# A change to a kernel

A Trainium2 kernel in Tile for eight cores. Each change is traced through the code before it is run; then its result is given, and at the end why.

## The inputs

From the reference program:

~~~python
D_MODEL = 2048
BATCH = 1
SEQ = 256
DEPTH = 1
ATT_WIDTH = D_MODEL // 2
ATT_HEAD_DIM = 64
ATT_HEADS = ATT_WIDTH // ATT_HEAD_DIM
ATT_KV_HEADS = 4
ATT_KV_WIDTH = ATT_KV_HEADS * ATT_HEAD_DIM
WINDOW = 128
ATT_BLOCK = 128
ML_WIDTH = D_MODEL // 2
ML_HEADS = 4
ML_HEAD_DIM = ML_WIDTH // ML_HEADS
ML_CHUNK = 64
CONV_WIDTH = 4
F_BIAS_LO = 3.0
F_BIAS_HI = 6.0
N_BRANCHES = 2
PEER_HEADS = 8
N_KEYS = 128
N_EXPERTS = N_KEYS * N_KEYS
PEER_KEY_DIM = 128
PEER_TOPK_HALF = 16
PEER_TOPK = 16
PEER_TOKEN_BLOCK = 128
EPS = 1e-6
NEG_INF = -1e30
IN_SIZES = (ATT_WIDTH, ATT_KV_WIDTH, ATT_KV_WIDTH,
            ML_WIDTH, ML_WIDTH, ML_WIDTH, ML_WIDTH, ML_HEADS, ML_HEADS,
            N_BRANCHES * D_MODEL)
IN_WIDTH = sum(IN_SIZES)
F_OFFSET = ATT_WIDTH + 2 * ATT_KV_WIDTH + 4 * ML_WIDTH + ML_HEADS
kernel_name = "hybrid_swa_mlstm_peer_block"
_drawn_inputs = setup_float32
def setup_float32(seed: int = 0) -> dict:
    key = jax.random.key(0)
    ks = jax.random.split(key, 20)
    f32 = jnp.float32
    def nrm(k, shape, scale):
        return jax.random.normal(k, shape, f32) * scale
    Dp = DEPTH
    b_in = nrm(ks[3], (Dp, IN_WIDTH), 0.02)
    b_in = b_in.at[:, F_OFFSET:F_OFFSET + ML_HEADS].add(jnp.linspace(F_BIAS_LO, F_BIAS_HI, ML_HEADS))
    return {
        "x": nrm(ks[0], (BATCH, SEQ, D_MODEL), 1.0),
        "norm_mix_g": 1.0 + nrm(ks[1], (Dp, D_MODEL), 0.02),
        "w_in": nrm(ks[2], (Dp, D_MODEL, IN_WIDTH), D_MODEL ** -0.5),
        "b_in": b_in,
        "conv_w": nrm(ks[4], (Dp, CONV_WIDTH, 2 * ML_WIDTH), CONV_WIDTH ** -0.5),
        "conv_b": nrm(ks[5], (Dp, 2 * ML_WIDTH), 0.02),
        "q_norm_g": 1.0 + nrm(ks[6], (Dp, ATT_HEAD_DIM), 0.02),
        "k_norm_g": 1.0 + nrm(ks[7], (Dp, ATT_HEAD_DIM), 0.02),
        "sinks": nrm(ks[8], (Dp, ATT_HEADS), 0.5),
        "ml_norm_g": 1.0 + nrm(ks[9], (Dp, ML_WIDTH), 0.02),
        "w_proj_att": nrm(ks[10], (Dp, ATT_WIDTH, D_MODEL), ATT_WIDTH ** -0.5),
        "w_proj_ml": nrm(ks[11], (Dp, ML_WIDTH, D_MODEL), ML_WIDTH ** -0.5),
        "w_out": nrm(ks[12], (Dp, D_MODEL, D_MODEL), D_MODEL ** -0.5),
        "norm_ffn_g": 1.0 + nrm(ks[13], (Dp, D_MODEL), 0.02),
        "w_peer_q": nrm(ks[14], (Dp, D_MODEL, PEER_HEADS * 2 * PEER_KEY_DIM), D_MODEL ** -0.5),
        "peer_keys": nrm(ks[15], (Dp, PEER_HEADS, 2, N_KEYS, PEER_KEY_DIM), PEER_KEY_DIM ** -0.5),
        "peer_u": nrm(ks[16], (Dp, N_EXPERTS, D_MODEL), D_MODEL ** -0.5),
        "peer_v": nrm(ks[17], (Dp, N_EXPERTS, D_MODEL), PEER_HEADS ** -0.5),
    }
def setup_float32(seed=0):
    import zlib
    import numpy as np
    out = dict(_drawn_inputs(seed))
    spreads = {}
    factors = {'norm_mix_g': 2.693,
     'conv_b': 36.402,
     'q_norm_g': 6.733,
     'k_norm_g': 6.597,
     'sinks': 143.628,
     'ml_norm_g': 15.082,
     'norm_ffn_g': 13.741}
    for name, (base, spread) in spreads.items():
        noise = np.random.default_rng([zlib.crc32(name.encode()), seed]).standard_normal(out[name].shape)
        drawn = base * np.exp(spread * noise) if base else spread * noise
        out[name] = __import__('jax').numpy.asarray(drawn.astype(out[name].dtype))
    for name, factor in factors.items():
        out[name] = (out[name] * factor).astype(out[name].dtype)
    return out
def setup_inputs():
    return {k: jnp.asarray(v).astype(jnp.bfloat16) for k, v in setup_float32(0).items()}
~~~

## The kernel

This version passes the check below. Parts that the changes do not touch are left out, as marked.

~~~python
import numpy as np
import concourse.bass as bass
import concourse.tile as tile
from concourse import mybir
from concourse.libnrt import get_dma_mask_from_physical
from concourse.replica_groups import get_cc_xor_peer_info
F32 = mybir.dt.float32
F16 = mybir.dt.float16
BF = mybir.dt.bfloat16
U32 = mybir.dt.uint32
A = mybir.AluOpType
ACT = mybir.ActivationFunctionType
AX = mybir.AxisListType
EIGHT = ("core_a", "core_b", "hbm")
GROUPS = [list(range(8))]
# ... lines 16 to 30 left out
def kernel(tc: tile.TileContext, ins: dict, outs: list) -> None:
    nc = tc.nc
    V, S, G, T, D = nc.vector, nc.scalar, nc.gpsimd, nc.tensor, nc.sync
    out = outs[0]
    x = ins["x"][0]
    w_in = ins["w_in"][0]
    b_in = ins["b_in"]
    pid = D.partition_id()
    head = pid // 2
    S_pid = S.partition_id()
    S_head = S_pid // 2
# ... lines 42 to 47 stand in the diff
        sel_np[c, c // 2] = 1.0
        sel_np[c, 4 + c // 2] = 1.0
        half_np[c, c % 2] = 1.0
    tab_d = nc.inline_tensor(np.concatenate([sel_np, half_np], axis=1), name="core_tab")
    ET = mybir.EngineType
    with (
        tc.sbuf_pool(name="keep", bufs=1) as kp,
        tc.psum_pool(name="pm", bufs=4) as pm,
        tc.psum_pool(name="pt", bufs=2) as pt,
        tc.psum_pool(name="pu", bufs=2) as pu,
    ):
        def sb(shape, dt, name, tag=None):
            return kp.tile(shape, dt, name=name, tag=tag or name)
        def bank(name):
            return pm.tile([128, 512], F32, name=name, tag="bank")
        identb = sb([128, 128], BF, "identb")
        V.memset(identb[:], 1.0)
        G.affine_select(out=identb[:], in_=identb[:], pattern=[[-1, 128]], compare_op=A.is_equal,
# ... lines 66 to 78 left out
        pcol = sb([128, 12], F32, "pcol")
        lcol = sb([128, 8], F32, "lcol")
# ... lines 81 to 85 left out
        def se(shape, dt, name, tag=None):
            return ep.tile(shape, dt, name=name, tag=tag or name)
        def after(inst, gate):
            if gate is not None:
                tc.add_manual_dep(inst.ins, gate.ins.name,
                                  mybir.DependencyInfo(mybir.DependencyClass.Sync, mybir.DependencyReason.DATA),
                                  reason="paced load")
        def wload(dst, c0, n, q=D, a=0, b=16):
            return q.dma_start(out=dst, in_=w_in[a * 128:b * 128, bass.ds(c0, n)].rearrange("(k p) c -> p k c", p=128))
        def u_load(e, gate=None):
            after(D.dma_start(out=uT[e][:].rearrange("p k f -> p (k f)"),
                              in_=ins["peer_u"][0, e * 128:(e + 1) * 128, :]), gate)
        def u_flip(e, act_only=False, halves=(0, 1)):
            for hf in halves:
                ps = (pu if hf == 0 else pm).tile([128, 8, 128], BF, name="ups", tag="up" if hf == 0 else "bank")
                for k in range(8):
                    g_ = T.transpose(ps[:, k, :], uT[e][:, hf * 8 + k, :], identb[:])
                if hf == 0 and not act_only:
                    V.tensor_copy(uT[e][:, 0:8, :], ps[:])
                else:
                    S.copy(uT[e][:, hf * 8:(hf + 1) * 8, :], ps[:])
            return g_
        ms = tc.manual_schedule(engines={ET.PE, ET.Activation, ET.SP, ET.DVE})
        ms.__enter__()
        ms_pool = tc.manual_schedule(engines={ET.Pool})
        ms_pool.__enter__()
        xTr = se([128, 16, 256], BF, "xTr", "x_e1")
        for a, b in ((0, 12), (12, 16)):
            D.dma_start_transpose(out=xTr[:, a:b, :], in_=x[:, a * 128:b * 128])
# ... lines 115 to 118 left out
        cw = ins["conv_w"][0]
        def rows(q, dst, src):
            q.dma_start(out=dst, in_=src.rearrange("(k p) -> k p", p=128))
        rows(S, grow[:], ins["norm_mix_g"][0])
        for m in range(2):
            S.dma_start(out=prow[m * 4:4 + m * 4, :], in_=cw[:, bass.ds(m * 128 + S_qk, 128)])
# ... lines 125 to 138 stand in the diff
        G.dma_start(out=tab[:], in_=tab_d[bass.ds(G_pid, 1), :].partition_broadcast(128))
        sel = tab[:, 0:8]
        hsel = tab[:, 8:10]
# ... lines 142 to 152 stand in the diff
        inv_d = se([128, 512], BF, "inv_d")
        V.memset(inv_d[:], 1.0 / 2048.0)
        epsc = se([128, 1], F32, "epsc")
        V.memset(epsc[:], EPS)
        warm = pu.tile([128, 512], F32, name="warm", tag="up")
        for _ in range(11):
            T.matmul(warm[:], lhsT=inv_d[:, 0:128], rhs=inv_d[:], start=True, stop=True)
        def columns(dst, src, n):
            pps = pt.tile([128, n], BF, name="pps", tag="tp")
            T.transpose(pps[:], src[:], identb[0:n, 0:n])
            V.tensor_copy(dst[:], pps[:])
        gcol = se([128, 16], F32, "gcol")
        pss = bank("pss")
        for a, b, e in ((0, 1, V), (1, 2, S), (2, 5, V), (5, 7, S), (7, 10, V), (10, 12, S), (12, 14, V), (14, 15, S), (15, 16, V)):
            if e is V:
                V.tensor_tensor(out=xsq[:, a:b, :], in0=xTr[:, a:b, :], in1=xTr[:, a:b, :], op=A.mult)
            else:
                S.activation(xsq[:, a:b, :], xTr[:, a:b, :], ACT.Square)
            for k in range(a, b):
                T.matmul(pss[:, 0:256], lhsT=inv_d[:, 0:128], rhs=xsq[:, k, :], start=k == 0, stop=k == 15)
                if k == 8:
                    gps_ = pt.tile([128, 16], BF, name="pps", tag="tp")
                    T.transpose(gps_[:], grow[:], identb[0:16, 0:16])
                    pps_ = pt.tile([128, 12], BF, name="pps", tag="tp")
                    T.transpose(pps_[:], prow[:], identb[0:12, 0:12])
        V.tensor_copy(gcol[:], gps_[:])
        V.tensor_copy(pcol[:], pps_[:])
        rbx = se([128, 256], F32, "rbx")
        S.activation(rbx[:], pss[:, 0:256], ACT.Abs_reciprocal_sqrt, bias=epsc[:])
        xT = se([128, 16, 256], F16, "xT")
        xr = se([128, 9, 256], F32, "xr", "w_e")
        nx = 0
        for k in range(16):
            if k % 2 == 1 or k == 8:
                (G if k in (3, 7, 11, 15) else V).tensor_tensor(out=xr[:, nx, :], in0=xTr[:, k, :], in1=rbx[:], op=A.mult)
                S.activation(xT[:, k, :], xr[:, nx, :], ACT.Copy, scale=gcol[:, k:k + 1])
                nx += 1
# ... lines 190 to 201 stand in the diff
        diag = se([128, 8, 128], F16, "diag")
        for i in range(8):
            (G if i < 4 else V).tensor_scalar(out=diag[:, i, :], in0=identb[:], scalar1=pcol[:, i:i + 1], scalar2=None, op0=A.mult)
        ones1 = se([128, 128], BF, "ones1")
        V.memset(ones1[:], 1.0)
        qkps = [bank("qkps") for m in range(2)]
        qk_mms = []
        for k in range(16):
# ... lines 210 to 217 stand in the diff
        identf = sb([128, 128], F32, "identf")
        for t_ in (identh, identf):
            G.memset(t_[:], 1.0)
            G.affine_select(out=t_[:], in_=t_[:], pattern=[[-1, 128]], compare_op=A.is_equal,
                            fill=0.0, base=0, channel_multiplier=1)
        trih = sb([128, 256], F16, "trih")
        G.memset(trih[:], 1.0)
        G.affine_select(out=trih[:, 0:128], in_=trih[:, 0:128], pattern=[[1, 128]], compare_op=A.is_ge,
                        fill=0.0, base=0, channel_multiplier=-1)
        ntrih = sb([128, 256], F16, "ntrih")
        V.tensor_scalar(out=ntrih[:], in0=trih[:], scalar1=-1.0, scalar2=None, op0=A.mult)
        ninf = sb([128, 1], F32, "ninf")
        G.memset(ninf[:], -3e38)
        mbig = sb([128, 256], F32, "mbig")
        G.memset(mbig[:], 0.0)
        G.affine_select(out=mbig[:, 0:128], in_=mbig[:, 0:128], pattern=[[1, 128]], compare_op=A.is_ge,
                        fill=1e30, base=0, channel_multiplier=-1)
        wg0 = se([128, 16, 256], BF, "wg0", "w_b")
# ... lines 236 to 242 stand in the diff
        rr3 = se([128, 2, 3], F32, "rr3")
        gqs = se([128, 64], F32, "gqs")
        gks = se([128, 64], F32, "gks")
        ift = se([128, 2, 8], F32, "ift")
        snk = se([128, 2], F32, "snk")
# ... lines 248 to 250 left out
        atps, atqs = {}, {}
        def att_mm2(t, a, b):
            if a > 0:
                atps[t] = bank("atps")
            else:
                atqs[t] = pu.tile([128, 512], F32, name="atqs", tag="up")
            ps = atps[t] if a > 0 else atqs[t]
# ... lines 258 to 267 stand in the diff
        def att_sq(t):
            S.activation(sq3[:, t, 0:128], atqs[t][:, 0:128], ACT.Square, scale=0.125)
        def att_rms(t):
            V.tensor_reduce(out=ss3[:, t, :], in_=sq3[:, t, :].rearrange("p (h d) -> p h d", d=64), axis=AX.X, op=A.add)
# ... lines 272 to 282 stand in the diff
        ifh = se([128, 2, 2], F16, "ifh")
        def split16(dst, src):
            V.tensor_copy(dst[:, 0, :], src)
            V.tensor_tensor(out=dst[:, 1, :], in0=src, in1=dst[:, 0, :], op=A.subtract)
        att_proj(0)
        pc = pu.tile([128, 512], F32, name="cvps", tag="up")
        for m in range(2):
# ... lines 290 to 298 stand in the diff
        S.activation(nf[:], nf[:], ACT.Ln, bias=1.0)
        split16(ifh, iff[:, :, 0])
        V.tensor_scalar(out=gqs[:], in0=gqk[:, 0, :], scalar1=0.125, scalar2=None, op0=A.mult)
# ... lines 302 to 331 stand in the diff
        mattn = sb([128, 2, 256], BF, "mattn")
        G.memset(mattn[:], 0.0)
        for h in range(2):
            G.affine_select(out=mattn[:, h, 0:128], in_=mattn[:, h, 0:128], pattern=[[1, 128]],
                            compare_op=A.is_gt, fill=NEG, base=0, channel_multiplier=-1)
            G.affine_select(out=mattn[:, h, 128:256], in_=mattn[:, h, 128:256], pattern=[[-1, 128]],
                            compare_op=A.is_ge, fill=NEG, base=0, channel_multiplier=1)
        onesh = sb([128, 128], F16, "onesh")
        G.memset(onesh[:], 1.0)
        onesb = sb([128, 128], BF, "onesb")
        G.memset(onesb[:], 1.0)
        onesf = sb([128, 128], F32, "onesf")
        G.memset(onesf[:], 1.0)
        iota2 = sb([128, 128, 2], F16, "iota2")
        G.iota(iota2[:], pattern=[[1, 128], [0, 2]], base=0, channel_multiplier=0,
               allow_small_or_imprecise_dtypes=True)
        iota16 = sb([128, 16], F16, "iota16")
        G.iota(iota16[:], pattern=[[1, 16]], base=0, channel_multiplier=0,
               allow_small_or_imprecise_dtypes=True)
        phalf = sb([128, 8], F32, "phalf")
        G.memset(phalf[:], -0.5)
        ms_pool.__exit__(None, None, None)
        rows(D, lrow[0:1, :], b_in[0, bass.ds(4608 + pid * 128, 128)])
        rows(D, lrow[1:3, :], b_in[0, bass.ds(5640 + pid * 256, 256)])
# ... lines 356 to 385 stand in the diff
        atmp = se([128, 2, 128], F32, "atmp")
        for t in range(2):
            V.scalar_tensor_tensor(out=atmp[:, t, :], in0=pF[:, t * 128:128 + t * 128], scalar=1.0, in1=identf[:],
                                   op0=A.mult, op1=A.mult, accum_out=acol[:, t:t + 1])
        Dm = se([128, 384], F32, "Dm")
        V.scalar_tensor_tensor(out=Dm[:, 0:256], in0=cb[:], scalar=acol[:, 0:1], in1=mbig[:], op0=A.subtract, op1=A.max)
# ... lines 392 to 402 stand in the diff
        att_sq(0)
        S.activation(em[:], em[:], ACT.Exp, scale=-1.0)
        att_rms(0)
        Sc = se([128, 384], F16, "Sc")
        V.scalar_tensor_tensor(out=Sc[:], in0=pS[:, 0:384], scalar=1.0 / 16.0, in1=Dm[:], op0=A.mult, op1=A.mult)
        att_mm2(1, 0, 128)
        att_sq(1)
        att_qk(0)
# ... lines 411 to 418 stand in the diff
        S.activation(rr3[:, 1, :], rr3[:, 1, :], ACT.Exp, scale=-0.5)
        nsnk = se([128, 2], F32, "nsnk")
# ... lines 421 to 431 stand in the diff
        T.matmul(pD[:, 256:512], lhsT=onesb[:], rhs=sqn[:, 0:256], start=True, stop=False)
        T.matmul(pD[:, 256:512], lhsT=onesb[:], rhs=sqn[:, 256:512], start=False, stop=True)
        hn = se([128, 256], F32, "hn")
        hn2 = se([128, 256], F32, "hn2")
        dd = se([128, 256], F32, "dd")
        R = se([128, 256], F32, "R")
        so = se([128, 256], F32, "so")
# ... lines 439 to 441 left out
        for t in range(2):
            ps = pt.tile([128, 3, 128], F16, name="qkt", tag="tp")
            T.transpose(ps[:, 0, :], qd[:, t, :], identh[:])
            for h in range(2):
                T.transpose(ps[:, 1 + h, :], kd[:, t, h, :], identh[:])
# ... lines 447 to 467 stand in the diff
            nk = 128 if t == 0 else 256
            mo = 128 if t == 0 else 0
            ps = scp[t] = bank("sps")
            for h in range(2):
                o_ = ps[:, h * nk:(h + 1) * nk]
                T.matmul(o_, lhsT=identb[:], rhs=mattn[:, h, mo:256], start=True, stop=False)
                T.matmul(o_, lhsT=qT[:, t * 128:(t + 1) * 128],
                         rhs=kT[:, h, 0:nk], start=False, stop=True)
        def att_max(t):
# ... lines 477 to 482 left out
            V.tensor_tensor(out=es[:], in0=snk[:], in1=mx[:], op=A.add)
        def att_exp(t):
# ... lines 485 to 488 left out
            for h in range(2):
                S.activation(pe_[:, h, 0:nk], ps[:, h * nk:(h + 1) * nk], ACT.Exp, bias=mx[:, h:h + 1], accum_out=z[:, h:h + 1])
            S.activation(es[:], es[:], ACT.Exp)
        def att_norm(t):
            nk = 128 if t == 0 else 256
            z = zs[t]
            V.tensor_tensor(out=z[:], in0=z[:], in1=ess[t][:], op=A.add)
# ... lines 496 to 498 left out
        def att_out(t):
            nkt = 1 + t
            pT_ps = pt.tile([128, 4, 128], F16, name="pT_ps", tag="tp")
            pT = se([128, 4, 128], F16, f"pT{t}")
            for h in range(2):
                for j in range(nkt):
                    T.transpose(pT_ps[:, h * nkt + j, :], pn[t][:, h, j * 128:(j + 1) * 128], identh[:])
            V.tensor_copy(pT[:, 0:2 * nkt, :], pT_ps[:, 0:2 * nkt, :])
            return pT
        def att_av(t, pT):
# ... lines 509 to 523 stand in the diff
        att_exp(0)
        V.tensor_scalar(out=hn[:], in0=pN[:, 0:256], scalar1=hsel[:, 0:1], scalar2=None, op0=A.mult)
# ... lines 526 to 538 stand in the diff
        S.copy(send1[:, 0, :], pav[:, 0:256])
        V.scalar_tensor_tensor(out=send1[:, 1, :], in0=hn2[:], scalar=lcol[:, 5:6], in1=R[:], op0=A.mult, op1=A.mult)
        with nc.allow_low_precision(reason="a sum with one nonzero term"):
            V.tensor_reduce(out=fold[:], in_=identb[:].rearrange("p (r q) -> p q r", r=8), axis=AX.X, op=A.add)
        V.tensor_scalar(out=owner[:], in0=hsel, scalar1=tab[:, 3:4], scalar2=None, op0=A.mult)
        gbh = se([128, 4], F32, "gbh")
        V.tensor_scalar(out=gbh[:], in0=lcol[:, 1:5], scalar1=0.5, scalar2=None, op0=A.mult)
# ... lines 546 to 550 left out
        V.tensor_scalar(out=sd[:], in0=r1[:], scalar1=1.0, scalar2=None, op0=A.add)
        V.reciprocal(sd[:], sd[:])
        V.tensor_tensor(out=scol[:], in0=sd[:], in1=r1[:], op=A.mult)
        V.tensor_scalar(out=sbc[:], in0=rbx[:], scalar1=1.0, scalar2=None, op0=A.add)
        V.reciprocal(sbc[:], sbc[:])
        V.tensor_tensor(out=sbc[:], in0=sbc[:], in1=rbx[:], op=A.mult)
        e1 = se([128, 8, 2, 256], F16, "e1", "x_e1")
        with tc.collective(replica_groups=GROUPS, shared_outs=[e1[:]], sems=1) as cc:
# ... lines 559 to 565 stand in the diff
        def gate_tanh(j, src):
# ... lines 567 to 575 stand in the diff
        ns = [0, 0, 0]
        def merge(m):
            c_ = slice(m * 256, (m + 1) * 256)
            pA = bank("pA")
            pM = bank("pM")
            for k in range(8):
                T.matmul(pA[:, 0:256], lhsT=wpa[:, k, m * 128:(m + 1) * 128], rhs=e1[:, k, 0, :], start=k == 0, stop=k == 7)
            V.scalar_tensor_tensor(out=mg1[:, c_], in0=gt[:, m, :], scalar=1.0, in1=pA[:, 0:256], op0=A.add, op1=A.mult)
            for k in range(8):
                g_ = T.matmul(pM[:, 0:256], lhsT=wpm[:, k, m * 128:(m + 1) * 128], rhs=e1[:, k, 1, :], start=k == 0, stop=k == 7)
            V.scalar_tensor_tensor(out=mg2[:, c_], in0=gt[:, 2 + m, :], scalar=1.0, in1=pM[:, 0:256], op0=A.add, op1=A.mult)
            V.tensor_tensor(out=send2[:, m, :], in0=mg1[:, c_], in1=mg2[:, c_], op=A.add)
        e2 = se([128, 2, 8, 256], F16, "e2", "x_e2")
        with tc.collective(replica_groups=GROUPS, shared_outs=[e2[:]], sems=2) as cc:
            for m in range(2):
                merge(m)
                ns[m] = cc.remote_dma_broadcast_einops(e2[:, m], send2[:, m, :], remote_sem=cc.sems[m], repeat="R p f -> S p R f")
            sent = cc.last_trigger
            for m in range(2):
                cc.wait_inc(cc.sems[m], ns[m], acquire=[e2[:, m]])
        pxo = pt.tile([128, 4, 128], BF, name="pxo", tag="tp")
# ... lines 597 to 599 left out
        S.copy(xownT[:].rearrange("p m (t q) -> p (m t) q", t=2), pxo[:])
        u_flip(0)
        gate = u_flip(1)
        u_load(2, gate)
        u_load(3)
        keys = se([128, 2, 128], BF, "keys")
        D.dma_start(out=keys[:], in_=ins["peer_keys"][0, 0].rearrange("c n k -> n c k"))
        pO2 = [bank(f"pO2{m}") for m in range(2)]
# ... lines 608 to 615 left out
        for m in range(2):
            V.scalar_tensor_tensor(out=x2[:, m, :], in0=pO2[m][:, 0:256], scalar=0.5, in1=xownT[:, m, :], op0=A.mult, op1=A.add)
            V.scalar_tensor_tensor(out=send3[:, m * 256:(m + 1) * 256], in0=x2[:, m, :], scalar=lcol[:, 6 + m:7 + m], in1=sbc[:],
                                   op0=A.mult, op1=A.mult)
        for m in range(2):
            V.tensor_tensor(out=zt[:, m, :], in0=x2[:, m, :], in1=sbc[:], op=A.mult)
            S.activation(sqz[:, m, :], zt[:, m, :], ACT.Square)
        pq = bank("pq")
        u_flip(2)
        u_flip(3)
        pkT = pt.tile([128, 2, 128], BF, name="pkT", tag="tp")
        for c in range(2):
            T.transpose(pkT[:, c, :], keys[:, c, :], identb[:])
        S.copy(keysT[:], pkT[:])
        with tc.collective(replica_groups=GROUPS, shared_outs=[yall[:], ysum[:]], sems=3) as cc:
            for m in range(2):
                ns[m] = cc.remote_dma_broadcast_einops(yall[:, m], send3[:, m * 256:(m + 1) * 256], remote_sem=cc.sems[m],
# ... lines 633 to 639 left out
            ns[2] = cc.remote_dma_broadcast_einops(ysum[:], send3[:, 512:516], remote_sem=cc.sems[2], repeat="R p f -> S p R f")
            sent = cc.last_trigger
            for m in range(2):
                cc.wait_inc(cc.sems[m], ns[m], acquire=[yall[:, m]])
            cc.wait_inc(cc.sems[2], ns[2], acquire=[ysum[:]])
        D.dma_start_transpose(out=uA[:], in_=ins["peer_u"][0, 512:1152, :])
        D.dma_start_transpose(out=uB[:], in_=ins["peer_u"][0, 1152:2048, :])
# ... lines 647 to 652 left out
        def v_load(n, gate=None):
            q, b = n // 4, n % 4
            after(D.dma_start(out=vt[:, 4 * b:4 * b + 4, q * 512:(q + 1) * 512],
                              in_=ins["peer_v"][0, b * 512:(b + 1) * 512, q * 512:(q + 1) * 512].rearrange("(i p) f -> p i f", p=128)), gate)
# ... lines 657 to 660 left out
        V.tensor_reduce(out=ss4[:], in_=ysum[:].rearrange("p r t -> p t r"), axis=AX.X, op=A.add)
        V.tensor_tensor(out=ss2[:], in0=ss4[:, 0:2], in1=ss4[:, 2:4], op=A.add)
        V.scalar_tensor_tensor(out=se2[:], in0=scol[:], scalar=EPS, in1=scol[:], op0=A.mult, op1=A.mult)
        V.scalar_tensor_tensor(out=ss2[:], in0=ss2[:], scalar=1.0 / 8.0, in1=se2[:], op0=A.mult, op1=A.add)
        G.tensor_tensor(out=r2[:], in0=ss2[:], in1=phalf[:, 0:2], op=A.pow)
        r2h = sl([128, 2], F32, "r2h")
        V.tensor_scalar(out=r2h[:], in0=r2[:], scalar1=0.5, scalar2=None, op0=A.mult)
        rdg = sl([128, 2, 128], F16, "rdg")
        prb = bank("prb")
        for t in range(2):
            V.tensor_scalar(out=rdg[:, t, :], in0=identh[:], scalar1=r2[:, t:t + 1], scalar2=None, op0=A.mult)
        qpT = sl([128, 2, 256], F16, "qpT")
        gate = None
        pqp = [bank("pqp") for c in range(2)]
# ... lines 675 to 682 left out
        for c in range(2):
            S.copy(qpT[:, c, :], pqp[c][:, 0:256])
# ... lines 685 to 687 left out
        for m in range(2):
            for r in range(0, 8, 2):
                V.tensor_tensor(out=xs[:, m, r:r + 2, :], in0=yall[:, m, r:r + 2, :],
                                in1=rbc[:].unsqueeze(1).to_broadcast([128, 2, 256]), op=A.mult)
        def scores():
            psc = bank("psc")
# ... lines 694 to 697 left out
            for t in range(2):
                S.copy(sc[:, 2 * t:2 * t + 2, :].rearrange("p a n -> p (a n)"), psc[:, t * 256:(t + 1) * 256])
# ... lines 700 to 716 left out
        def topk():
# ... lines 718 to 723 left out
            for t in range(2):
                V.tensor_tensor(out=cand[:, t, :].rearrange("p (a b) -> p a b", b=16),
                                in0=tv[:, 2 * t, :].unsqueeze(2).to_broadcast([128, 16, 16]),
                                in1=tv[:, 2 * t + 1, :].unsqueeze(1).to_broadcast([128, 16, 16]), op=A.add)
# ... lines 728 to 734 left out
            for t in range(2):
                S.activation(ge[:, t, :], cv[:, t, :], ACT.Tanh, bias=nmx[:, t:t + 1], scale=r2h[:, t:t + 1])
# ... lines 737 to 746 left out
            V.tensor_scalar(out=gd[:], in0=ge[:], scalar1=-1.0, scalar2=1.0, op0=A.mult, op1=A.add)
            V.tensor_tensor(out=eq[:], in0=paf[:].rearrange("p t c k -> p (t c) k").unsqueeze(3).to_broadcast([128, 4, 16, 16]),
                            in1=iota16[:].unsqueeze(1).unsqueeze(1).to_broadcast([128, 4, 16, 16]), op=A.is_equal)
            V.reciprocal(gd[:], gd[:])
            V.tensor_tensor(out=eq[:], in0=eq[:], in1=tif[:].unsqueeze(2).to_broadcast([128, 4, 16, 16]), op=A.mult)
            for t in range(2):
                V.scalar_tensor_tensor(out=ge[:, t, :], in0=ge[:, t, :], scalar=1.0, in1=gd[:, t, :], op0=A.add, op1=A.mult,
                                       accum_out=zg[:, t:t + 1])
            with nc.allow_low_precision(reason="a sum with one nonzero integer below 128"):
                for t in range(2):
                    V.tensor_reduce(out=pk[:, t, 0:2, :], in_=eq[:, 2 * t:2 * t + 2], axis=AX.X, op=A.add)
# ... lines 758 to 766 left out
        def route():
            ppk = pt.tile([16, 3, 256], F16, name="ppk", tag="tp")
            for t in range(2):
                for c in range(3):
                    T.transpose(ppk[:, c, t * 128:(t + 1) * 128], pk[:, t, c, :], identh[:])
            send4 = sl([16, 8, 3, 32], F16, "send4")
            V.tensor_copy(send4[:].rearrange("p s c f -> p c s f"), ppk[:].rearrange("p c (s f) -> p c s f", f=32))
            with tc.collective(replica_groups=GROUPS, shared_outs=[ijg[:]], sems=1) as cc:
                n = cc.remote_dma_broadcast_einops(ijg[:].rearrange("p c f -> p (c f)"), send4[:].rearrange("p s c f -> p s (c f)"),
                                                   remote_sem=cc.sems[0], rearrange="R p S f -> S (R p) f")
                cc.wait_inc(cc.sems[0], n, acquire=[ijg[:]])
# ... lines 778 to 780 left out
        def col2(c, a, b):
            return ijg[:, c, 2 * a:2 * b].rearrange("p (a b) -> p a b", b=2).unsqueeze(2).to_broadcast([128, b - a, 128, 2])
        def hot(a, b):
            io = iota2[:].unsqueeze(1).to_broadcast([128, b - a, 128, 2])
# ... lines 785 to 787 left out
        def w_mm(q):
            pw = pu.tile([128, 4, 128], F32, name="pw", tag="up")
# ... lines 790 to 792 left out
            (V.tensor_copy if q == 7 else S.copy)(Ws[:, :, :, q * 4:q * 4 + 4].rearrange("p s i t -> p t (s i)"), pw[:])
        x2t = sl([128, 2, 256], F32, "x2t")
        x2r = []
        def x2_rows():
# ... lines 797 to 803 left out
            for t in range(2):
                dst = x2r[t][:].rearrange("p (r f) -> p r f", r=8)
                with tc.collective(replica_groups=GROUPS, shared_outs=[dst], sems=1) as cc:
                    n = cc.remote_dma_broadcast_einops(dst, x2t[:, t, :], remote_sem=cc.sems[0], rearrange="R (S p) f -> S p R f")
                    cc.wait_inc(cc.sems[0], n, acquire=[dst])
        def w_send():
            with tc.collective(replica_groups=GROUPS, shared_outs=[Wt[:]], sems=1) as cc:
                n = cc.remote_dma_broadcast_einops(Wt[:].rearrange("p s i t -> p s (i t)"), Ws[:].rearrange("p s i t -> p s (i t)"),
                                                   remote_sem=cc.sems[0], rearrange="R p S f -> S p R f")
                cc.wait_inc(cc.sems[0], n, acquire=[Wt[:]])
# ... lines 814 to 823 left out
        for i in range(16):
            ps = bank("aps")
            gate = None
            for k in range(16):
                g_ = T.matmul(ps[:, 0:256], lhsT=uT[i][:, 2 * (k % 8) + k // 8, :], rhs=xs[:, k // 8, k % 8, :],
                              start=k == 0, stop=k == 15)
                gate = gate or g_
# ... lines 831 to 862 left out
        def scatter(cc, j, t, a, b):
            return cc.remote_dma_broadcast_einops(oR[t][:, a:b], oT[t][:, a:b], remote_sem=cc.sems[j],
                                                  rearrange="R (S p) f -> S (R p) f")
        def gather(cc, j, t, a, b):
            return cc.remote_dma_broadcast_einops(fall[t][:, a:b], fin[t][:, a:b], remote_sem=cc.sems[j],
# ... lines 868 to 885 left out
        with tc.collective(replica_groups=GROUPS, shared_outs=[oR[0][:]], sems=1) as cc:
            n = scatter(cc, 0, 0, 0, 2048)
            cc.wait_inc(cc.sems[0], n, acquire=[oR[0][:]])
        down(1, 0, {10: chunk(0, 0), 14: chunk(0, 1)})
        down(1, 1, {2: chunk(0, 2), 6: chunk(0, 3)})
        with tc.collective(replica_groups=GROUPS, shared_outs=[fall[0], oR[1][:, 0:1024]], sems=2) as cc:
            n = gather(cc, 0, 0, 0, 2048)
            n2 = scatter(cc, 1, 1, 0, 1024)
            cc.wait_inc(cc.sems[0], n, acquire=[fall[0]])
            store(0, 0, 2048)
            cc.wait_inc(cc.sems[1], n2, acquire=[oR[1][:, 0:1024]])
# ... lines 897 to 912 left out
        def gather_block(cc, j):
            c, n = BLOCKS[j]
            return cc.remote_dma_broadcast_einops(part[j][:], oT[1][:, c:c + n], remote_sem=cc.sems[j + 2], repeat="R p f -> S p R f")
# ... lines 916 to 923 left out
        with tc.collective(replica_groups=GROUPS, shared_outs=[fall[1][:], oR[1][:, 1024:1664], part[0][:], part[1][:]], sems=5) as cc:
# ... lines 925 to 928 left out
            cc.wait_inc(cc.sems[0], nA, acquire=[fall[1][:, 0:1024]])
            store(1, 0, 1024)
            cc.wait_inc(cc.sems[1], nB, acquire=[oR[1][:, 1024:1664]])
# ... lines 932 to 935 left out
            cc.wait_inc(cc.sems[2], n0, acquire=[part[0][:]])
            sum_block(0)
            cc.wait_inc(cc.sems[3], n1, acquire=[part[1][:]])
            sum_block(1)
            cc.wait_inc(cc.sems[4], nC, acquire=[fall[1][:, 1024:1664]])
# ... lines 941 to 943 left out
~~~

## The check

Each version is built for the chip and then run in the instruction-level simulator with its race detector on. The run must end, and the outputs must be finite and agree with the reference within bounds. A version can fail by a data race, a semaphore race, a deadlock, NaN or inf, wrong values, a read of memory that it has not written, or a refusal by the build. The simulator fills memory that was never written with NaN and refuses most reads of bytes that still belong to an earlier tile. Tile gives a tile its slot at its first write; tiles of one tag take their slots in the order in which the code first writes them, while other ready work may be reordered; a deadlock over slots is found when the kernel is built. The race detector takes semaphore waits and drains, with what follows from them, as order. Queue order serves between TensorE's matmuls and transposes, except in the row-tile case below; on another engine it does not order a compute instruction's write after an earlier compute instruction's read, whatever the distance. It also counts as data races, when nothing orders them, two engines on one PSUM bank and 32-partition quadrant, reads included; two matmuls from different row tiles of one tiling mode into one bank and quadrant; and two Pool instructions in which different Q7 cores both read or both write the same 16 partitions, the cores being counted from each operand's start partition. A wait on an engine's compute instruction covers its earlier compute instructions. Most reads of SBUF or PSUM bytes last written under another tensor's name are refused, padding included.

## Change 1, to the kernel above

~~~diff
--- before.py
+++ after.py
@@ -42,6 +42,7 @@
     G_pid = G.partition_id()
     G_head = G_pid // 2
     D_qk, S_qk, G_qk = (p % 2 * 1024 + p // 2 * 256 for p in (pid, S_pid, G_pid))
+    D_kv, G_kv = (p % 2 * 256 + p // 2 * 64 for p in (pid, G_pid))
     sel_np = np.zeros((8, 8), np.float32)
     half_np = np.zeros((8, 2), np.float32)
     for c in range(8):
@@ -125,14 +126,12 @@
         rows(S, prow[10:12, :], b_in[0, bass.ds(1536 + S_qk, 256)])
         wqk = se([128, 16, 256], BF, "wqk", "w_a")
         wload(wqk[:, 0:8, :], 1536 + S_qk, 256, S, 0, 8)
-        wat = se([128, 16, 264], BF, "wat", "w_d")
+        wat = se([128, 16, 256], BF, "wat", "w_d")
         wload(wqk[:, 8:16, :], 1536 + D_qk, 256, D, 8, 16)
-        wmv = se([128, 16, 128], BF, "wmv")
-        wo = se([128, 16, 128], BF, "wo")
-        wload(wat[:, :, 256:264], 5632, 8)
-        wload(wat[:, :, 128:192], 1024 + head * 64, 64)
-        wload(wat[:, :, 192:256], 1280 + head * 64, 64)
-        brow = se([128, 392], BF, "brow")
+        wx = se([128, 16, 256], BF, "wx")
+        wload(wat[:, :, 192:200], 5632, 8)
+        wload(wat[:, :, 128:192], 1024 + D_kv, 64)
+        brow = se([128, 456], BF, "brow")
         V.memset(brow[:], 0.0)
         rows(G, prow[8:10, :], ins["conv_b"][0, bass.ds(G_qk, 256)])
         tab = se([128, 10], F32, "tab")
@@ -142,11 +141,10 @@
         gqk = se([128, 2, 64], BF, "gqk")
         G.dma_start(out=gqk[:, 0, :], in_=ins["q_norm_g"][0:1, :].partition_broadcast(128))
         G.dma_start(out=gqk[:, 1, :], in_=ins["k_norm_g"][0:1, :].partition_broadcast(128))
-        G.dma_start(out=brow[0:1, 256:264], in_=b_in[0:1, 5632:5640])
+        G.dma_start(out=brow[0:1, 192:200], in_=b_in[0:1, 5632:5640])
         G.dma_start(out=brow[0:1, 0:128], in_=b_in[0:1, bass.ds(G_pid * 128, 128)])
-        G.dma_start(out=brow[0:1, 128:256].rearrange("o (j c) -> o j c", j=2),
-                    in_=b_in[0:1, 1024:1536].rearrange("o (j c) -> o j c", j=2)[:, :, bass.ds(G_head * 64, 64)])
-        G.dma_start(out=brow[0:1, 264:392], in_=b_in[0:1, bass.ds(3584 + G_pid * 128, 128)])
+        G.dma_start(out=brow[0:1, 128:192], in_=b_in[0:1, bass.ds(1024 + G_kv, 64)])
+        G.dma_start(out=brow[0:1, 200:456], in_=b_in[0:1, bass.ds(3584 + G_qk, 256)])
         snk_b = se([128, 2], BF, "snk_b")
         G.dma_start(out=snk_b[:], in_=ins["sinks"][0:1, :].partition_broadcast(128))
         xsq = se([128, 16, 256], BF, "xsq", "x_e2")
@@ -190,12 +188,12 @@
             else:
                 V.scalar_tensor_tensor(out=xT[:, k, :], in0=xTr[:, k, :], scalar=gcol[:, k:k + 1], in1=rbx[:], op0=A.mult, op1=A.mult)
         S.preload_act_table_set("silu_and_others")
-        mqk = se([128, 512], F16, "mqk")
-        mv = se([128, 256], F16, "mv")
-        bqk = se([128, 2, 512], F16, "bqk")
-        bv = se([128, 2, 256], F16, "bv")
+        mqk = se([128, 640], F16, "mqk")
+        mx_ = se([128, 512], F16, "mx_")
+        bqk = se([128, 2, 640], F16, "bqk")
+        bx = se([128, 2, 512], F16, "bx")
         pad = se([128, 2], F16, "pad")
-        pair = tc.collective(replica_groups=GROUPS, shared_outs=[bqk[:], bv[:], pad[:]], sems=3)
+        pair = tc.collective(replica_groups=GROUPS, shared_outs=[bqk[:], bx[:], pad[:]], sems=3)
         pcc = pair.__enter__()
         xpre = se([128, 2, 260], F16, "xpre", "t2_2")
         V.memset(xpre[:, :, 0:3], 0.0)
@@ -210,8 +208,9 @@
             for m in range(2):
                 qk_mms.append(T.matmul(qkps[m][:, 0:256], lhsT=wqk[:, k, m * 128:(m + 1) * 128], rhs=xT[:, k, :],
                                        start=k == 0, stop=k == 15))
-        after(wload(wmv[:], 3584 + pid * 128, 128), qk_mms[0])
+        after(wload(wx[:], 3584 + D_qk, 256), qk_mms[0])
         after(wload(wat[:, 0:8, 0:128], pid * 128, 128, D, 0, 8), qk_mms[20])
+        after(wload(wat[:, 8:16, 0:128], pid * 128, 128, D, 8, 16), qk_mms[31])
         for m in range(2):
             S.activation(xpre[:, m, 3:259], qkps[m][:, 0:256], ACT.Identity, bias=pcol[:, 10 + m:11 + m])
         identh = sb([128, 128], F16, "identh")
@@ -236,7 +235,6 @@
         wg1 = se([128, 16, 256], BF, "wg1", "w_e")
         qd = se([128, 2, 128], F16, "qd")
         kd = se([128, 2, 2, 128], F16, "kd")
-        va = se([128, 2, 64], F16, "va")
         iff = se([128, 2, 2], F32, "iff")
         sq3 = se([128, 2, 192], F32, "sq3")
         ss3 = se([128, 2, 3], F32, "ss3")
@@ -258,10 +256,12 @@
             for k in range(16):
                 T.matmul(ps[:, a:b], lhsT=xT[:, k, t * 128:(t + 1) * 128], rhs=wat[:, k, a:b], start=k == 0, stop=False)
             T.matmul(ps[:, a:b], lhsT=ones1[:], rhs=brow[:, a:b], start=False, stop=True)
+        kv_copies = []
         def att_proj(t):
-            att_mm2(t, 128, 264)
+            att_mm2(t, 128, 200)
             ps = atps[t]
-            V.tensor_tensor(out=ift[:, t, :], in0=ps[:, 256:264], in1=sel, op=A.mult)
+            kv_copies.append(V.tensor_copy(mqk[:, 512 + t * 64:576 + t * 64], ps[:, 128:192]))
+            V.tensor_tensor(out=ift[:, t, :], in0=ps[:, 192:200], in1=sel, op=A.mult)
             V.tensor_reduce(out=iff[:, t, :], in_=ift[:, t, :].rearrange("p (a b) -> p a b", b=4), axis=AX.X, op=A.add)
             V.scalar_tensor_tensor(out=nf[:, t:t + 1], in0=iff[:, t, 1:2], scalar=-1.0, in1=iff[:, t, 1:2], op0=A.mult, op1=A.min)
             V.tensor_scalar(out=mf[:, t:t + 1], in0=iff[:, t, 1:2], scalar1=0.0, scalar2=None, op0=A.min)
@@ -272,11 +272,10 @@
             S.activation(rr3[:, t, :], ss3[:, t, :], ACT.Ln, bias=epsc[:])
             S.activation(rr3[:, t, :], rr3[:, t, :], ACT.Exp, scale=-0.5)
         def att_qk(t):
-            ps = atps[t]
             for h in range(2):
                 V.scalar_tensor_tensor(out=qd[:, t, h * 64:(h + 1) * 64], in0=atqs[t][:, h * 64:(h + 1) * 64],
                                        scalar=rr3[:, t, h:h + 1], in1=gqs[:], op0=A.mult, op1=A.mult)
-            V.scalar_tensor_tensor(out=kd[:, t, 0, 0:64], in0=ps[:, 128:192], scalar=rr3[:, t, 2:3], in1=gks[:],
+            V.scalar_tensor_tensor(out=kd[:, t, 0, 0:64], in0=bqk[:, 0, 512 + t * 64:576 + t * 64], scalar=rr3[:, t, 2:3], in1=gks[:],
                                    op0=A.mult, op1=A.mult)
             V.tensor_copy(kd[:, t, 1, 64:128], kd[:, t, 0, 0:64])
         lfh = se([128, 2, 2], F16, "lfh")
@@ -290,9 +289,7 @@
             for i in range(4):
                 T.matmul(pc[:, m * 256:(m + 1) * 256], lhsT=diag[:, m * 4 + i, :], rhs=xpre[:, m, i:i + 256], start=i == 0, stop=i == 3)
         for m in range(2):
-            gate = S.activation(mqk[:, m * 256:(m + 1) * 256], pc[:, m * 256:(m + 1) * 256], ACT.Silu, bias=pcol[:, 8 + m:9 + m])
-        after(wload(wat[:, 8:16, 0:128], pid * 128, 128, D, 8, 16), gate)
-        wload(wo[:], 4608 + pid * 128, 128)
+            S.activation(mqk[:, m * 256:(m + 1) * 256], pc[:, m * 256:(m + 1) * 256], ACT.Silu, bias=pcol[:, 8 + m:9 + m])
         S.preload_act_table_set("natural_log_exp_and_others")
         att_proj(1)
         S.activation(nf[:], nf[:], ACT.Exp)
@@ -302,30 +299,51 @@
         V.tensor_copy(gks[:], gqk[:, 1, :])
         V.tensor_tensor(out=lf[:], in0=mf[:], in1=nf[:], op=A.subtract)
         split16(lfh, lf[:])
-        for t in range(2):
-            S.copy(va[:, t, :], atps[t][:, 192:256])
-            S.activation(sq3[:, t, 128:192], atps[t][:, 128:192], ACT.Square, scale=0.125)
-        mvps = pu.tile([128, 512], F32, name="mvps", tag="up")
-        for t in range(2):
-            o_ = mvps[:, t * 128:(t + 1) * 128]
-            for k in range(16):
-                T.matmul(o_, lhsT=xT[:, k, t * 128:(t + 1) * 128], rhs=wmv[:, k, :], start=k == 0, stop=False)
-            T.matmul(o_, lhsT=ones1[:], rhs=brow[:, 264:392], start=False, stop=True)
-        gate = S.copy(mv[:], mvps[:, 0:256])
-        got = 0
-        passed = pcc.remote_sem_update_broadcast(pcc.sems[2]).ins.remote_sem_inc()
-        for arm in tc.SwitchCoreId([ET.Pool]):
-            h = arm.logical % 2
-            me = arm.pa.phys
-            peer = get_cc_xor_peer_info(arm.logical, 1, node_id_4=arm.node_id_4)
-            to = ((peer.peer_pid, peer.peer_routing_id, peer.peer_dma_mask),
-                  (arm.pa.pnc, arm.pa.rid, get_dma_mask_from_physical(me, me)))
-            for dst, src, sem in ((bqk, mqk, 0), (bv, mv, 1)):
+        pF = bank("pF")
+        def over(col):
+            return col.to_broadcast([128, 128])
+        def decay_sum(ps, tri, last):
+            for p in range(2):
+                T.matmul(ps, lhsT=over(lfh[:, p, 0:1]), rhs=tri[:], start=p == 0, stop=False)
+                T.matmul(ps[:, 128:256], lhsT=over(lfh[:, p, 1:2]), rhs=tri[:, 0:128], start=False, stop=last and p == 1)
+        def decay():
+            decay_sum(pF[:, 0:256], ntrih, False)
+            for p in range(2):
+                for t in range(2):
+                    T.matmul(pF[:, t * 128:(t + 1) * 128], lhsT=over(ifh[:, p, t:t + 1]), rhs=identh[:], start=False, stop=p == 1 and t == 1)
+            decay_sum(pF[:, 256:512], trih, True)
+        pS = bank("pS")
+        def qk_scores():
+            for j in range(0, 512, 256):
+                T.matmul(pS[:, 0:256], lhsT=bqk[:, 1, j:j + 128], rhs=bqk[:, 0, j:j + 256], start=j == 0, stop=j == 256)
+            for j in range(0, 512, 256):
+                T.matmul(pS[:, 256:384], lhsT=bqk[:, 1, j + 128:j + 256], rhs=bqk[:, 0, j + 128:j + 256], start=j == 0, stop=j == 256)
+        def exchange(sem, dst, src):
+            got = 0
+            for arm in tc.SwitchCoreId([ET.Pool]):
+                h = arm.logical % 2
+                me = arm.pa.phys
+                peer = get_cc_xor_peer_info(arm.logical, 1, node_id_4=arm.node_id_4)
+                to = ((peer.peer_pid, peer.peer_routing_id, peer.peer_dma_mask),
+                      (arm.pa.pnc, arm.pa.rid, get_dma_mask_from_physical(me, me)))
                 for p, r, mask in to:
                     pcc.remote_dma(dst[:, h, :], src[:], remote_sem=pcc.sems[sem], pid=p, routing_id=r, dma_engine_mask=mask)
-            got = sum(mask.bit_count() for p, r, mask in to)
-        pcc.wait_inc(pcc.sems[0], got, acquire=[bqk[:]])
-        pcc.wait_inc(pcc.sems[1], got, acquire=[bv[:]])
+                got = sum(mask.bit_count() for p, r, mask in to)
+            pcc.wait_inc(pcc.sems[sem], got, acquire=[dst[:]])
+        passed = pcc.remote_sem_update_broadcast(pcc.sems[2]).ins.remote_sem_inc()
+        exchange(0, bqk, mqk)
+        for t in range(2):
+            ps = pu.tile([128, 512], F32, name="xps", tag="up")
+            for k in range(16):
+                T.matmul(ps[:, 0:256], lhsT=xT[:, k, t * 128:(t + 1) * 128], rhs=wx[:, k, :], start=k == 0, stop=False)
+                if t == 1 and k == 6:
+                    decay()
+                    qk_scores()
+            T.matmul(ps[:, 0:256], lhsT=ones1[:], rhs=brow[:, 200:456], start=False, stop=True)
+            gate = S.copy(mx_[:, t * 256:(t + 1) * 256], ps[:, 0:256])
+        for t in range(2):
+            S.activation(sq3[:, t, 128:192], bqk[:, 0, 512 + t * 64:576 + t * 64], ACT.Square, scale=0.125)
+        exchange(1, bx, mx_)
         pcc.wait_inc(pcc.sems[2], passed, acquire=[pad[:]])
         pair.__exit__(None, None, None)
         G.memset(kd[:], 0.0)
@@ -356,30 +374,28 @@
         rows(D, lrow[3:5, :], b_in[0, bass.ds(7688 + pid * 256, 256)])
         rows(D, lrow[5:6, :], ins["ml_norm_g"][0])
         rows(D, lrow[6:8, :], ins["norm_ffn_g"][0])
-        after(wload(wg0[:], 5640 + pid * 256, 256), gate)
+        after(wload(wg0[:], 5640 + pid * 256, 256), kv_copies[1])
         wpam = se([128, 16, 256], BF, "wpam", "w_a")
         wpa = wpam[:, 0:8, :]
         wpm = wpam[:, 8:16, :]
         wou = se([128, 16, 256], BF, "wou", "w_d")
-        wload(wg1[:], 7688 + pid * 256, 256)
+        wload(wg1[:, 0:8, :], 7688 + pid * 256, 256, D, 0, 8)
+        after(wload(wg1[:, 8:16, :], 7688 + pid * 256, 256, D, 8, 16), gate)
         D.dma_start(out=wpa, in_=ins["w_proj_att"][0].rearrange("(k p) c -> p k c", p=128))
         D.dma_start(out=wpm, in_=ins["w_proj_ml"][0].rearrange("(k p) c -> p k c", p=128))
         xown = se([128, 2, 256], BF, "xown")
         D.dma_start(out=xown[:], in_=x[:, bass.ds(pid * 256, 256)].rearrange("(t p) c -> p t c", p=128))
         u_load(0)
         D.dma_start(out=wou[:], in_=ins["w_out"][0].rearrange("(k p) c -> p k c", p=128))
-        pF = bank("pF")
-        def over(col):
-            return col.to_broadcast([128, 128])
-        def decay_sum(ps, tri, last):
-            for p in range(2):
-                T.matmul(ps, lhsT=over(lfh[:, p, 0:1]), rhs=tri[:], start=p == 0, stop=False)
-                T.matmul(ps[:, 128:256], lhsT=over(lfh[:, p, 1:2]), rhs=tri[:, 0:128], start=False, stop=last and p == 1)
-        decay_sum(pF[:, 0:256], ntrih, False)
-        for p in range(2):
-            for t in range(2):
-                T.matmul(pF[:, t * 128:(t + 1) * 128], lhsT=over(ifh[:, p, t:t + 1]), rhs=identh[:], start=False, stop=p == 1 and t == 1)
-        decay_sum(pF[:, 256:512], trih, True)
+        gt = se([128, 4, 256], F16, "gt")
+        gps = {}
+        def gate_mm(j, a=0, b=16):
+            w = wg0 if j < 2 else wg1
+            if a == 0:
+                gps[j] = bank("gps") if j == 2 else pu.tile([128, 512], F32, name="gps", tag="up")
+            for k in range(a, b):
+                g_ = T.matmul(gps[j][:, 0:256], lhsT=w[:, k, (j % 2) * 128:(j % 2 + 1) * 128], rhs=xT[:, k, :], start=k == 0, stop=k == 15)
+            return g_
         cb = se([128, 256], F32, "cb")
         V.tensor_tensor_scan(out=cb[:], data0=pF[:, 0:256], data1=ninf[:].to_broadcast([128, 256]), initial=-3e38, op0=A.max, op1=A.max)
         acol = se([128, 2], F32, "acol")
@@ -392,11 +408,6 @@
         V.scalar_tensor_tensor(out=Dm[:, 256:384], in0=cb[:, 128:256], scalar=acol[:, 1:2], in1=mbig[:, 0:128],
                                op0=A.subtract, op1=A.max)
         S.activation(Dm[:], Dm[:], ACT.Exp, scale=-1.0)
-        pS = bank("pS")
-        for j in range(0, 512, 256):
-            T.matmul(pS[:, 0:256], lhsT=bqk[:, 1, j:j + 128], rhs=bqk[:, 0, j:j + 256], start=j == 0, stop=j == 256)
-        for j in range(0, 512, 256):
-            T.matmul(pS[:, 256:384], lhsT=bqk[:, 1, j + 128:j + 256], rhs=bqk[:, 0, j + 128:j + 256], start=j == 0, stop=j == 256)
         em = se([128, 256], F32, "em")
         V.tensor_tensor(out=em[:], in0=pF[:, 256:512], in1=cb[:], op=A.add)
         att_mm2(0, 0, 128)
@@ -411,8 +422,8 @@
         V.tensor_reduce(out=ss3[:, 1, :], in_=sq3[:, 1, :].rearrange("p (h d) -> p h d", d=64), axis=AX.X, op=A.add)
         pN = bank("pN")
         for h in range(2):
-            T.matmul(pN[:, h * 256:(h + 1) * 256], lhsT=bv[:, h, 0:128], rhs=Sc[:, 0:256], start=True, stop=False)
-            T.matmul(pN[:, h * 256 + 128:(h + 1) * 256], lhsT=bv[:, h, 128:256], rhs=Sc[:, 256:384], start=False, stop=True)
+            T.matmul(pN[:, h * 256:(h + 1) * 256], lhsT=bx[:, 0, h * 128:(h + 1) * 128], rhs=Sc[:, 0:256], start=True, stop=False)
+            T.matmul(pN[:, h * 256 + 128:(h + 1) * 256], lhsT=bx[:, 0, 256 + h * 128:384 + h * 128], rhs=Sc[:, 256:384], start=False, stop=True)
         sqn = se([128, 512], BF, "sqn")
         S.activation(rr3[:, 1, :], ss3[:, 1, :], ACT.Ln, bias=epsc[:])
         S.activation(sqn[:], pN[:], ACT.Square)
@@ -421,11 +432,9 @@
         V.tensor_copy(snk[:], snk_b[:])
         V.tensor_scalar(out=nsnk[:], in0=snk_b[:], scalar1=-1.0, scalar2=None, op0=A.mult)
         att_qk(1)
-        pO = pu.tile([128, 512], F32, name="pO", tag="up")
-        def o_mm(a, b):
-            for k in range(a, b):
-                T.matmul(pO[:, 0:256], lhsT=wo[:, k, :], rhs=xT[:, k, :], start=k == 0, stop=k == 15)
-        o_mm(0, 8)
+        ot = se([128, 2, 128], F16, "ot")
+        oh = bx[:, 1, :].rearrange("p (t h c) -> p t h c", t=2, h=2)
+        gate_mm(0, 0, 8)
         pD = bank("pD")
         T.matmul(pD[:, 0:256], lhsT=onesh[:], rhs=Sc[:, 0:256], start=True, stop=False)
         T.matmul(pD[:, 128:256], lhsT=onesh[:], rhs=Sc[:, 256:384], start=False, stop=True)
@@ -447,21 +456,17 @@
             V.tensor_copy(qT[:, t * 128:(t + 1) * 128], ps[:, 0, :])
             V.tensor_copy(kT[:, :, t * 128:(t + 1) * 128], ps[:, 1:3, :])
         columns(lcol, lrow, 8)
-        o_mm(8, 16)
+        V.tensor_scalar(out=ot[:], in0=oh[:, :, 0, :], scalar1=hsel[:, 0:1], scalar2=None, op0=A.mult)
+        V.scalar_tensor_tensor(out=ot[:], in0=oh[:, :, 1, :], scalar=hsel[:, 1:2], in1=ot[:], op0=A.mult, op1=A.add)
+        gate_mm(0, 8, 16)
+        pot = pt.tile([128, 256], F16, name="pot", tag="tp")
+        for t in range(2):
+            T.transpose(pot[:, t * 128:(t + 1) * 128], ot[:, t, :], identh[:])
         V.tensor_tensor(out=dd[:], in0=dd[:], in1=em[:], op=A.max)
         V.scalar_tensor_tensor(out=dd[:], in0=dd[:], scalar=EPS, in1=dd[:], op0=A.mult, op1=A.mult)
         V.scalar_tensor_tensor(out=R[:], in0=pD[:, 256:512], scalar=1.0 / 256.0, in1=dd[:], op0=A.mult, op1=A.add)
         V.tensor_scalar(out=R[:], in0=R[:], scalar1=1e-18, scalar2=1e18, op0=A.max, op1=A.min)
         S.activation(R[:], R[:], ACT.Ln)
-        gt = se([128, 4, 256], F16, "gt")
-        gps = {}
-        def gate_mm(j, a=0, b=16):
-            w = wg0 if j < 2 else wg1
-            if a == 0:
-                gps[j] = bank("gps") if j == 2 else pu.tile([128, 512], F32, name="gps", tag="up")
-            for k in range(a, b):
-                g_ = T.matmul(gps[j][:, 0:256], lhsT=w[:, k, (j % 2) * 128:(j % 2 + 1) * 128], rhs=xT[:, k, :], start=k == 0, stop=k == 15)
-            return g_
         pn = [se([128, 2, 256], F16, f"pn{t}") for t in range(2)]
         scp, mxs, ess, pes, zs = {}, {}, {}, {}, {}
         def att_mm(t):
@@ -509,15 +514,15 @@
             nkt = 1 + t
             for h in range(2):
                 for j in range(nkt):
-                    T.matmul(pav[h * 64:(h + 1) * 64, t * 128:(t + 1) * 128], lhsT=va[:, j, :], rhs=pT[:, h * nkt + j, :],
+                    T.matmul(pav[h * 64:(h + 1) * 64, t * 128:(t + 1) * 128], lhsT=bqk[:, 1, 512 + j * 64:576 + j * 64], rhs=pT[:, h * nkt + j, :],
                              start=j == 0, stop=j == nkt - 1)
         att_mm(1)
         att_max(1)
         att_mm(0)
-        V.tensor_scalar(out=so[:], in0=pO[:, 0:256], scalar1=lcol[:, 0:1], scalar2=-40.0, op0=A.add, op1=A.max)
+        V.tensor_scalar(out=so[:], in0=pot[:], scalar1=-40.0, scalar2=None, op0=A.max)
         att_max(0)
         send1 = se([128, 2, 256], F16, "send1")
-        gate_mm(0)
+        gate_mm(1)
         att_exp(1)
         S.activation(so[:], so[:], ACT.Exp, scale=-1.0)
         S.activation(so[:], so[:], ACT.Ln, bias=1.0)
@@ -526,13 +531,13 @@
         att_norm(1)
         V.scalar_tensor_tensor(out=hn2[:], in0=pN[:, 256:512], scalar=hsel[:, 1:2], in1=hn[:], op0=A.mult, op1=A.add)
         att_norm(0)
-        gate_mm(1, 0, 3)
+        gate_mm(2, 0, 6)
         pT1 = att_out(1)
-        gate_mm(1, 3, 5)
+        gate_mm(2, 6, 10)
         pT0 = att_out(0)
         V.scalar_tensor_tensor(out=R[:], in0=R[:], scalar=0.5, in1=so[:], op0=A.mult, op1=A.add)
         S.activation(R[:], R[:], ACT.Exp, scale=-1.0)
-        gate_mm(1, 5, 8)
+        gate_mm(2, 10, 12)
         pav = bank("pav")
         att_av(1, pT1)
         att_av(0, pT0)
@@ -559,7 +564,7 @@
             n = cc.remote_dma_broadcast_einops(e1[:], send1[:], remote_sem=cc.sems[0], repeat="R p a f -> S p R a f")
             cc.wait_inc(cc.sems[0], n, acquire=[e1[:]])
             sent = cc.last_trigger
-        gate = gate_mm(1, 8, 16)
+        gate = gate_mm(2, 12, 16)
         after(D.dma_start(out=wq_p[:], in_=ins["w_peer_q"][0].rearrange("(k p) c -> p k c", p=128)), gate)
         u_load(1)
         S.preload_act_table_set("gelu_and_others")
@@ -567,9 +572,9 @@
             S.activation(gt[:, j, :], src, ACT.Tanh, bias=gbh[:, j:j + 1], scale=0.5)
         gate_tanh(0, gps[0][:, 0:256])
         gate_tanh(1, gps[1][:, 0:256])
-        for j in range(2, 4):
-            gate_mm(j)
-            gate_tanh(j, gps[j][:, 0:256])
+        gate_tanh(2, gps[2][:, 0:256])
+        gate_mm(3)
+        gate_tanh(3, gps[3][:, 0:256])
         mg1 = se([128, 512], F32, "mg1", "t2_0")
         mg2 = se([128, 512], F32, "mg2", "t2_1")
         send2 = se([128, 2, 256], F16, "send2")
~~~

### Trace

1. The hunks, in order.
- Registers `D_kv`, `G_kv`.
- Loads: `wat` 264 to 256 columns, `wmv`/`wo` become `wx`, `brow` 392 to 456.
- Bias DMAs follow the new columns.
- `mqk` and `bqk` widen to 640; `mv`/`bv` become `mx_`/`bx` of 512.
- Gates become `qk_mms[0]`, `[20]`, `[31]`; `va` goes.
- `att_proj` works on 128:200 and copies K or V to `mqk`.
- `att_qk` reads K from `bqk`.
- `decay`, `qk_scores` move into the `xps` loop; the exchange becomes two calls on sems 0 and 1.
- `wg0`, `wg1` gates change; `gate_mm` moves up.
- `pN` reads `bx`; `pO` goes; `ot` and `pot` (tag `tp`) come.
- `att_av` reads `bqk`; `so` reads `pot`; gate matmuls shift, `gps[2]` before `pav`.

2. Column offsets. `D_kv = p%2*256 + p//2*64`: core 0 loads 1024, core 1 loads 1280 (V head 0), core 6 loads 1216 (K head 3), core 7 loads 1472 (V head 3). The old code gave each core both at `head*64`. `wx` at `3584 + D_qk`: core 0 gets 3584, the mLSTM v of its head; core 1 gets 3584+1024 = 4608, the o columns; core 7 gets 4608+768. `brow[0:1, 200:456]` uses `3584 + G_qk`, the same split; `brow[0:1, 128:192]` uses `1024 + G_kv`. Segments 0:128, 128:192, 192:200, 200:456 tile 456 exactly, and `V.memset(brow[:], 0.0)` covers the other partitions. These agree.

3. Are unwritten `wat` columns read? 200:256 is never loaded. The reads are `wat[:, k, a:b]` with (128, 200) and (0, 128), so never. `wou`, next of tag `w_d`, is loaded whole before use. Columns 0:128 arrive in halves gated by `qk_mms[20]` and `qk_mms[31]`; the list has 16×2 = 32 entries, so 31 exists.

4. Is the source whole before exchange 0? `mqk` 0:512 comes from the two Silu activations; 512:576 and 576:640 from `kv_copies` for t = 0 and 1, on VectorE, F32 PSUM to F16 SBUF, disjoint bytes. Both `att_proj` calls precede `exchange(0, bqk, mqk)`, and `src[:]` is the whole tile, so Tile orders the send behind all four writers. `dst[:, h, :]` with `h = arm.logical % 2` puts the even core's data in slot 0 and the odd core's in slot 1, 640 columns each.

5. Do the readers pick the right slot? K: `bqk[:, 0, 512 + t*64 ...]`, even core, K. V: `bqk[:, 1, 512 + j*64 ...]`, odd core, V. Conv q and k stay in slots 0 and 1. `mx_` holds t*256 + c, tokens on partitions. `pN` for h = 1 uses `bx[:, 0, 128:256]` for t = 0 and `384:512` for t = 1: the second half of v in each token block. `oh` views `bx[:, 1, :]` as t, h, c with strides 256, 128, 1, and `hsel` is one at `c % 2`, so core 7 takes columns 4608+768+128 onward, the old `4608 + pid*128`. Two transposes by `identh` give [channel, token], as `pO` did, and the bias came through `brow`. Dropping `lcol[:, 0:1]` from `so` therefore loses nothing.

6. Semaphores. `passed` is still issued before the sends and waited on before `pair.__exit__`. Each exchange sends to peer and self on one sem, and `got` sums both masks inside the same arm. Can increments of exchange 1 satisfy the wait of exchange 0? `pcc.sems[sem]` differs, 0 against 1, and each is waited on once. No.

7. Can the early PE read of `bqk` lock up? At t = 1, k = 6 PE runs `decay()` and then `qk_scores()`, which wait for the acquire after sem 0. That wait needs both cores' `mqk`: Silu from `cvps` and copies from `atps`, all issued by PE earlier. Pool's earlier work is constants and DMAs. ACT runs the nf Exp/Ln before the `mx_` copies, so `lfh` and `ifh` need nothing from PE's blocked part. The ACT squares of `bqk` follow both `mx_` copies; exchange 1 needs only those copies, which come once PE resumes. No cycle appears.

8. Reads inside the open collective: `qk_scores` and the `sq3` squares precede `pair.__exit__`, yet both follow `wait_inc(..., acquire=[dst[:]])`. That acquire makes Pool's wait the ordering write for those bytes.

9. Slots of `up` (2): `warm` s0, `cvps` s1, `xps` s0 and s1, `atqs[0]` s0 after the copy, `atqs[1]` s1, `gps[0]` s0 after `att_qk(0)`, `gps[1]` s1 after `att_qk(1)`, `gps[3]` s0 after `gate_tanh(0)`. Each release precedes the claim in every engine's order.

10. Slots of `bank` (4): `pss`, `qkps`×2, `atps[0]`, `atps[1]`, `pF`, `pS`, `pN`, `pD`, `sps` for 1, `sps` for 0, `gps[2]`, `pav`, `pA`. `pF` and `pS` take the `qkps` slots, freed by the `xpre` activations before the loop. `gps[2]` needs one of the four tiles before it gone: `pD`'s last reads, `dd` and `R`, stand ahead of `att_norm(0)` and are independent of that matmul. `pav` needs one more of them gone, such as `sps` for t = 1, freed by `att_exp(1)`. The second merge's `pA` and `pM` can take the slots of `pav`, freed by the copy to `send1`, and of `gps[2]`, freed by `gate_tanh(2)`. This drains.

11. Tag `tp` (2): `qkt`×2, `pps`, `pot`, then the two `pT_ps`. `pT_ps` for t = 0 takes the slot of `pot`, whose reader `so` stands earlier on VectorE. `ot` waits for `bx`, which Pool already acquires, so no loop forms there.

12. PSUM flags and banks. Does `decay` inside an open `xps` group clear its bits? The Trainium skill's PSUM page says `first_mm` clears the whole 2 KiB bank; `pF`, `pS` and `xps` are separate tiles in separate banks, so the open group keeps its bits. The same holds for `gps[2]`, spread over four calls with start at k = 0 and stop at k = 15. VectorE and ACT sharing `atqs` banks are ordered by Tile.

13. Gates. SP order: `wg0` waits on `kv_copies[1]`, `wg1` 8:16 on the last `mx_` copy, later `wou` on `att_mm2(1, 0, 128)`. PE needs from SP before those points only `wx` and `wat`, issued earlier. `gate` is bound by the `xps` loop before use.

14. Legality. F16 transposes go to F16 PSUM; `pot` feeds one VectorE input. All new VectorE pairs start at partition 0. K and o in F16 lose about 2^-11 relative, of the order of the F16 values beside them. Space grows 128+256+512+512+1024+512-256-256 = 2432 bytes per partition; the total cannot be formed here.

15. Weighing: no fault was reached. The riskiest new access is PE's `bqk` read in mid-loop, closed by the sem 0 acquire in `exchange`. What remains is two switch blocks inside one collective, and the space total. The forecast is a pass.

Verdict before the run: it passes the check (chance of passing: 80 in 100).

### Result

The version passed the check.

## Why change 1 passed

A near version read memory that it had not written, or went out of bounds:

~~~text
concourse.bass_interp.WorkerFailure: Worker process crashed during simulation: 1 (exit code 1), 2 (exit code 1), 3 (exit code 1), 4 (exit code 1), 5 (exit code 1), 6 (exit code 1), 7 (exit code 1), 8 (exit code 1)
Worker 1 raised RuntimeError: Attempt to read data for sbuf tensor bqk_255 (id: 46) accessed memory that's uninitialized
(The other workers' errors are in this exception's `raised`, and on stderr.)
~~~

From that version to this one:

~~~diff
--- before.py
+++ after.py
@@ -319,4 +319,18 @@
             for j in range(0, 512, 256):
                 T.matmul(pS[:, 256:384], lhsT=bqk[:, 1, j + 128:j + 256], rhs=bqk[:, 0, j + 128:j + 256], start=j == 0, stop=j == 256)
+        def exchange(sem, dst, src):
+            got = 0
+            for arm in tc.SwitchCoreId([ET.Pool]):
+                h = arm.logical % 2
+                me = arm.pa.phys
+                peer = get_cc_xor_peer_info(arm.logical, 1, node_id_4=arm.node_id_4)
+                to = ((peer.peer_pid, peer.peer_routing_id, peer.peer_dma_mask),
+                      (arm.pa.pnc, arm.pa.rid, get_dma_mask_from_physical(me, me)))
+                for p, r, mask in to:
+                    pcc.remote_dma(dst[:, h, :], src[:], remote_sem=pcc.sems[sem], pid=p, routing_id=r, dma_engine_mask=mask)
+                got = sum(mask.bit_count() for p, r, mask in to)
+            pcc.wait_inc(pcc.sems[sem], got, acquire=[dst[:]])
+        passed = pcc.remote_sem_update_broadcast(pcc.sems[2]).ins.remote_sem_inc()
+        exchange(0, bqk, mqk)
         for t in range(2):
             ps = pu.tile([128, 512], F32, name="xps", tag="up")
@@ -330,18 +344,5 @@
         for t in range(2):
             S.activation(sq3[:, t, 128:192], bqk[:, 0, 512 + t * 64:576 + t * 64], ACT.Square, scale=0.125)
-        got = 0
-        passed = pcc.remote_sem_update_broadcast(pcc.sems[2]).ins.remote_sem_inc()
-        for arm in tc.SwitchCoreId([ET.Pool]):
-            h = arm.logical % 2
-            me = arm.pa.phys
-            peer = get_cc_xor_peer_info(arm.logical, 1, node_id_4=arm.node_id_4)
-            to = ((peer.peer_pid, peer.peer_routing_id, peer.peer_dma_mask),
-                  (arm.pa.pnc, arm.pa.rid, get_dma_mask_from_physical(me, me)))
-            for dst, src, sem in ((bqk, mqk, 0), (bx, mx_, 1)):
-                for p, r, mask in to:
-                    pcc.remote_dma(dst[:, h, :], src[:], remote_sem=pcc.sems[sem], pid=p, routing_id=r, dma_engine_mask=mask)
-            got = sum(mask.bit_count() for p, r, mask in to)
-        pcc.wait_inc(pcc.sems[0], got, acquire=[bqk[:]])
-        pcc.wait_inc(pcc.sems[1], got, acquire=[bx[:]])
+        exchange(1, bx, mx_)
         pcc.wait_inc(pcc.sems[2], passed, acquire=[pad[:]])
         pair.__exit__(None, None, None)
~~~

The easiest place to break was the early read of `bqk` inside the `xps` loop: `qk_scores()` at `t == 1 and k == 6`, then, after the loop, the `sq3` squares. All of it reads bytes that only the remote pushes write.

As written here, without `block_collective=True`, `cc.wait_inc` executes nothing by itself. It makes this core's later accesses to the `acquire=` buffers wait for the count. A read written above it therefore gets no wait.

In the near version the send and `pcc.wait_inc(pcc.sems[0], got, acquire=[bqk[:]])` stood after the loop and after the squares. Nothing held those reads and nothing had written `bqk`, so the run stopped with "Attempt to read data for sbuf tensor bqk_255 ... uninitialized". The message names the tensor, not the instruction; the first such reader in TensorE's order is `qk_scores()`, so it is the likely one.

Here `exchange(0, bqk, mqk)` stands above the loop, after both `kv_copies` and the Silu writes of `mqk`. The matmuls and squares come later in the code and wait for semaphore 0. `exchange(1, bx, mx_)` follows the `mx_` copies and precedes every read of `bx`.

The rule comes from the tool's settled behaviour of `wait_inc`; the message shows the result of missing it.

On a chip. No chip run of this version is shown, and a pass in the simulator leaves that open.

The trace in hindsight. The forecast was right. Steps 7 and 8 decided it: the reads of `bqk` follow `acquire=[dst[:]]` of the first exchange.

Step 8 is false in "That acquire makes Pool's wait the ordering write": without `block_collective=True` no Pool wait runs, and the later readers themselves wait for the count. Step 11's "`ot` waits for `bx`, which Pool already acquires" repeats this. Step 7 is false in "Pool's earlier work is constants and DMAs": Pool also computes four slices of `xr` and four of `diag`. Of their inputs, `rbx` and `pcol` come from PE work issued before the loop, and `xTr` and `identb` need nothing from PE, so its conclusion stands. Step 13 is false in "only `wx` and `wat`": PE also needs `xTr` and `wqk[:, 8:16, :]` from SP, and both are issued before those gates too.

The run settles the doubts about two switch blocks in one collective and about space. Step 10 leaned partly on left-out lines.

To carry over. When reads of a remotely written buffer move earlier, check that the send and the `wait_inc` with that buffer in `acquire=` stand above the first read in the code, since only later accesses wait.
